# A change to a kernel

A Trainium2 kernel in raw Bass. Each change is traced through the code before it is run; then its result is given, and at the end why.

## The inputs

From the reference program:

~~~python
D_MODEL = 1024
BATCH = 1
SEQ = 128
DEPTH = 1
DEC_BATCH = 1
DEC_SEQ = 2048
PAST_LEN = 128
GRID_W = 64
D_MIX = D_MODEL
D_RNN = D_MIX // 2
D_HY = D_MIX - D_RNN
N_RNN_HEADS = 8
RNN_HEAD_DIM = D_RNN // N_RNN_HEADS
RG_CONV_W = 4
RG_C = 8.0
HY_CONV_W = 3
HY_ORDER = 2
HY_BANDS = 16
HY_EMB = 1 + 2 * HY_BANDS
HY_FH = 64
HY_DECAY_TARGET = 1e-2
HY_DECAY_PCT_SHORT = 0.3
HY_DECAY_PCT_LONG = 1.5
D_FF = ((8 * D_MODEL // 3 + 127) // 128) * 128
FFN_CONV_W = 3
D_IN = 2 * D_RNN + 3 * D_HY
N_MOD = 6
EPS = 1e-6
kernel_name = 'hymba_rglru_hyena_prefix_dit_step'
~~~

The reference program's inputs, by name, type and shape:

~~~text
x_prompt: float32 [1, 128, 1024]
x_sample: float32 [1, 2048, 1024]
state_rglru: float32 [1, 1, 2, 512]
c: float32 [1, 1024]
c_ctx: float32 [1024]
w_ada: float32 [1, 1024, 6144]
b_ada: float32 [1, 6144]
g_norm1: float32 [1, 1024]
g_norm2: float32 [1, 1024]
w_in: float32 [1, 1024, 2560]
rg_conv_w: float32 [1, 4, 512]
rg_conv_b: float32 [1, 512]
rg_gate_w: float32 [1, 2, 2, 8, 64, 64]
rg_gate_b: float32 [1, 2, 2, 512]
rg_a: float32 [1, 2, 512]
hy_conv_w: float32 [1, 3, 1536]
hy_conv_b: float32 [1, 1536]
hf_w1: float32 [1, 33, 64]
hf_b1: float32 [1, 64]
hf_w2: float32 [1, 64, 64]
hf_b2: float32 [1, 64]
hf_w3: float32 [1, 64, 2048]
hf_freq: float32 [1, 2, 64]
hy_bias: float32 [1, 2, 512]
g_rnn_out: float32 [1, 512]
g_hy_out: float32 [1, 512]
w_out: float32 [1, 1024, 1024]
w_up: float32 [1, 1024, 5632]
ffn_conv_w: float32 [1, 3, 3, 2816]
ffn_conv_b: float32 [1, 2816]
w_down: float32 [1, 2816, 1024]
g_final: float32 [1024]
~~~

## The kernel

This version passes the check below. Parts that the changes do not touch are left out, as marked.

~~~python
import math
from contextlib import ExitStack
import numpy as np
import concourse.bass as bass
from concourse import mybir
from concourse.alu_op_type import AluOpType as ALU
F32 = mybir.dt.float32
F32R = mybir.dt.float32r
ACT = mybir.ActivationFunctionType
P = 128
D_MODEL = 1024
KM = D_MODEL // P
SEQ_LAT, SEQ_CTX = 2048, 128
T = SEQ_LAT + SEQ_CTX
# ... lines 15 to 18 left out
D_FF = 2816
KF = D_FF // P
# ... lines 21 to 28 left out
TOKEN_BLOCKS = [(0, 448), (448, 448), (896, 448), (1344, 448), (1792, 384)]
NB = len(TOKEN_BLOCKS)
# ... lines 31 to 33 left out
POS_BLOCKS = [(s, min(512, POS - s)) for s in range(0, POS, 512)]
# ... lines 35 to 67 left out
def norm_semaphores(sem):
    names = ["x_loaded0", "x_loaded1", "x_loaded2", "squared", "folded", "summed", "mean_ready", "inverse_ready", "root_ready",
             "rstd_ready", "scaled_ready", "hi_ready", "lo_ready"]
# ... lines 71 to 91 left out
def norm_wait(engine, nb, name, count):
    engine.wait_ge(nb["sems"][name], nb["start"][name] + count)
# ... lines 94 to 101 left out
def norm_scalar(nc, act, nb, shift, xh):
# ... lines 103 to 113 left out
    def high(b, k):
        s, w = NORM_BLOCKS[b]
        m = LAT if s < CTX_AT else CTX
        n = KM * b + k
        norm_wait(act, nb, "scaled_ready", n + 1)
        scaled = nb["scaled"][:, n % SCALED_SLOTS, :w]
        if shift is None:
            hi = nc.scalar.activation(xh[:, k, s:s + w], scaled, ACT.Copy)
        else:
            hi = nc.scalar.activation(xh[:, k, s:s + w], scaled, ACT.Identity, bias=shift[:, k, m:m + 1])
        norm_inc(hi, nb, "hi_ready")
# ... lines 125 to 129 left out
    for b in range(NNB):
        for k in range(KM):
# ... lines 132 to 134 left out
            high(b, k)
            if b + 1 < NNB and k == 5:
                root(b + 1)
def norm_vector(nc, dve, nb, scale, shift, xh, xl):
# ... lines 139 to 147 left out
    def scaled(b, k):
# ... lines 149 to 153 left out
        if n >= SCALED_SLOTS:
            norm_wait(dve, nb, "lo_ready", n - SCALED_SLOTS + 1)
# ... lines 156 to 158 left out
    def low(b, k):
        s, w = NORM_BLOCKS[b]
        m = LAT if s < CTX_AT else CTX
        n = KM * b + k
        norm_wait(dve, nb, "hi_ready", n + 1)
        value, hi = nb["scaled"][:, n % SCALED_SLOTS, :w], xh[:, k, s:s + w].bitcast(F32)
        if shift is None:
            lo = nc.vector.tensor_tensor(xl[:, k, s:s + w], value, hi, ALU.subtract)
        else:
            lo = nc.vector.scalar_tensor_tensor(out=xl[:, k, s:s + w], in0=value, scalar=shift[:, k, m:m + 1],
                                                in1=hi, op0=ALU.add, op1=ALU.subtract)
        norm_inc(lo, nb, "lo_ready")
    inverse(0)
    lag = SCALED_SLOTS - 2
    for n in range(KM * NNB + lag):
        if n < KM * NNB:
            scaled(n // KM, n % KM)
        if n >= lag:
            low((n - lag) // KM, (n - lag) % KM)
# ... lines 178 to 196 left out
def norm_tensor(pe, nb, ones, ident, first_product):
# ... lines 198 to 222 left out
    for b in range(NNB):
        if b + 1 < NNB:
            spread(b + 1)
        if sum(TOKEN_BLOCKS[done]) <= 256 * b:
# ... lines 227 to 230 left out
    for i in range(done, NB):
        first_product(i)
def wait_for_block(pe, nb, i):
    norm_wait(pe, nb, "lo_ready", KM * -(-sum(TOKEN_BLOCKS[i]) // 256))
def weight_buffers(sb, sem, zero, tag):
    return {
        "zero": zero[:].unsqueeze(2).broadcast_to([P, KM, P]),
        "whole": sb(tag + "_w_whole", [P, KM, P], F32),
        "hi": sb(tag + "_w_hi", [P, 2, KM, P], F32R),
        "lo": sb(tag + "_w_lo", [P, 2, KM, P], F32R),
        "loaded": sem(f"{tag}_w_loaded"),
        "hi_ready": sem(f"{tag}_w_hi_ready"),
        "ready": sem(f"{tag}_w_ready"),
        "block_done": sem(f"{tag}_block_done"),
    }
def weight_split(nc, pool, wb, n, u, first=False):
    pool.wait_ge(wb["loaded"], n * 16 + 16)
    if not first:
        pool.wait_ge(wb["block_done"], (n - 1) * NB)
    nc.gpsimd.tensor_tensor(wb["hi"][:, u], wb["whole"][:], wb["zero"], ALU.add).then_inc(wb["hi_ready"], 1)
    pool.wait_ge(wb["hi_ready"], n + 1)
    nc.gpsimd.tensor_tensor(wb["lo"][:, u], wb["whole"][:], wb["hi"][:, u].bitcast(F32),
                            ALU.subtract).then_inc(wb["ready"], 1)
def norm_and_weight_splits(nc, pool, nb, wb, units, zeroed=None, zero_ready=None):
    for b in range(NNB):
        norm_gpsimd(nc, pool, nb, b)
        if b in (0, 3):
            weight_split(nc, pool, wb, b // 3, b // 3, first=True)
    if zeroed is not None:
        norm_wait(pool, nb, "summed", NNB)
        nc.gpsimd.memset(zeroed[:], 0.0).then_inc(zero_ready, 1)
    with pool.Fori(1, units // 2) as pair:
        for u in range(2):
            weight_split(nc, pool, wb, pair * 2 + u, u)
def product_block(pe, out, wb, u, xh, xl, s, w):
# ... lines 266 to 270 left out
    last.then_inc(wb["block_done"], 1)
def modulation(nc, sem, d, keep):
# ... lines 273 to 278 left out
    SLOTS = 8
    with ExitStack() as ctx:
# ... lines 281 to 310 left out
        with nc.Block() as block:
# ... lines 312 to 430 left out
            def _(pool):
# ... lines 432 to 437 left out
                for n, (layer, b) in enumerate(flat):
                    pool.wait_ge(counted, n + 1)
                    count = turns[:, n % SLOTS, :POS_BLOCKS[b][1]]
                    nc.gpsimd.tensor_scalar(count, count, -round_magic, None, ALU.add).then_inc(turns_done, 1)
                pool.wait_ge(filled, FILLED["act_c"])
            @block.tensor
            def _(pe):
# ... lines 445 to 455 left out
                for n, (layer, b) in enumerate(flat):
# ... lines 457 to 459 left out
                    if layer == 1:
                        pe.wait_ge(sine_done, flat.index((0, b)) + 1)
# ... lines 462 to 472 left out
def in_proj(nc, sem, d, keep):
    with ExitStack() as ctx:
# ... lines 475 to 499 left out
        wb = weight_buffers(sb, sem, keep["zero"], "in")
# ... lines 501 to 522 left out
        with nc.Block() as block:
            @block.sync
            def _(sp):
# ... lines 526 to 538 left out
                sp.wait_ge(wb["ready"], 1)
# ... lines 540 to 544 left out
                for n in range(N_IN):
# ... lines 546 to 552 left out
                    if n + 2 < N_IN:
                        sp.wait_ge(wb["ready"], n + 2)
# ... lines 555 to 568 left out
            def _(act):
                def evict(n):
                    kind, _ = UNITS[n]
                    if kind == "y":
                        if stores_before(n):
                            act.wait_ge(result_stored, 16 * stores_before(n))
                        for b, (s, w) in enumerate(TOKEN_BLOCKS):
                            act.wait_ge(wb["block_done"], n * NB + b + 1)
                            nc.scalar.activation(result[:, s:s + w], banks[:, b, :w],
                                                 ACT.Gelu_apprx_tanh).then_inc(bank_free, 1)
                        act.wait_ge(bank_free, n * NB + NB)
# ... lines 580 to 585 left out
                    for b, (s, w) in enumerate(TOKEN_BLOCKS):
                        act.wait_ge(wb["block_done"], n * NB + b + 1)
# ... lines 588 to 592 left out
                def gates(ct, direction):
                    job = 2 * ct + direction
                    root = (forward_h, backward_h)[direction]
                    if direction:
                        act.wait_ge(input_ready, job)
                    elif ct:
                        act.wait_ge(mixed_stored, 16 * ct)
                    for gate in range(2):
                        at = gb0 + (2 * direction + gate) * CT + ct
                        for b, (s, w) in enumerate(TOKEN_BLOCKS):
                            n = gate_number(ct, direction, gate, b)
                            act.wait_ge(gate_mm, n + 1)
                            if gate == 0:
                                to = root[:, s:s + w]
                            elif direction == 0:
                                to = gated_x[:, s:s + w]
                            else:
                                to = gate_i[:, b % 2, :w]
                                if ct * NB + b >= 2:
                                    act.wait_ge(x_gated, ct * NB + b - (b >= 2) * 1 if b >= 2 else ct * NB)
                            nc.scalar.activation(to, norm_banks[:, n % 3, :w], ACT.Sigmoid,
                                                 bias=params[:, at:at + 1]).then_inc(gate_done, 1)
                    at = direction * CT + ct
                    act.wait_ge(gate_done, gate_number(ct, direction, 1, 0))
                    if job:
                        act.wait_ge(scanned, 2 * job)
                    nc.scalar.activation(decay, root, ACT.Exp, scale=keep["nsp8"][:, at:at + 1]).then_inc(decay_done, 1)
                    act.wait_ge(decay_done, 2 * job + 1)
                    nc.scalar.activation(root, root, ACT.Tanh, scale=keep["sp4"][:, at:at + 1]).then_inc(decay_done, 1)
                    act.wait_ge(decay_done, 2 * job + 2)
                    nc.scalar.activation(root, root, ACT.Sqrt).then_inc(root_done, 1)
# ... lines 624 to 630 left out
            def _(dve):
                own = Steps(dve, tap_done)
                def convolve(n):
                    kind, tile = UNITS[n]
                    channel, first_tap, y = (tile, 0, x) if kind == "x" else (CT + tile, 1, result)
                    dve.wait_ge(bank_free, n * NB + NB)
# ... lines 637 to 658 left out
                def scan(ct, direction):
# ... lines 660 to 667 left out
                    else:
                        dve.wait_ge(x_gated, NB * (ct + 1))
# ... lines 670 to 715 left out
            def _(pe):
                def first_product(b):
                    s, w = TOKEN_BLOCKS[b]
                    if b == 0:
                        pe.wait_ge(wb["ready"], 1)
                    wait_for_block(pe, nb, b)
                    product_block(pe, banks[:, b, :w], wb, 0, xh, xl, s, w)
                def unit(n):
                    pe.wait_ge(wb["ready"], n + 1)
                    for b, (s, w) in enumerate(TOKEN_BLOCKS):
                        pe.wait_ge(bank_free, (n - 1) * NB + b + 1)
# ... lines 727 to 772 left out
def hyena(nc, sem, d, keep, finished):
    with ExitStack() as ctx:
# ... lines 775 to 785 left out
        gates = sb("hy_gates", [P, T])
# ... lines 787 to 826 left out
        with nc.Block() as block:
            @block.sync
            def _(sp):
# ... lines 830 to 842 left out
                def load_gates(ct, order):
                    sp.dma_start(gates[:], d["pre"][ct + (1 + order) * CT]).then_inc(gates_loaded, 16)
# ... lines 845 to 893 left out
            def _(pe):
                def batch(stage, j, ct, order, turn, f_turn):
# ... lines 896 to 929 left out
                    elif stage == "turn_back":
                        if j == 0:
                            pe.wait_ge(out["first"], turn * 8 + 8)
# ... lines 933 to 1046 left out
            def _(act):
                def batch(stage, j, ct, order, turn, f_turn):
# ... lines 1049 to 1051 left out
                    if stage == "turn_rows":
                        act.wait_ge(mm[stage], turn * 4 + j + 1)
                        nc.scalar.activation(rows[:, 4 * j:4 * j + 4].rearrange("p q c -> p (q c)"), bank,
                                             ACT.Copy).then_inc(out[stage], 1)
# ... lines 1056 to 1062 left out
                    elif stage == "f_first":
                        act.wait_ge(mm[stage], f_turn * 8 + j + 1)
                        nc.scalar.activation(
                            f_by_channel[:, :, 8 * j:8 * j + 8].rearrange("p r (q b) -> p r q b", b=2),
                            filtered.rearrange("p (q r b) -> p r q b", q=4, b=2), ACT.Copy).then_inc(out[stage], 1)
                    elif stage == "second":
# ... lines 1069 to 1074 left out
                        nc.scalar.activation(to[0:64], bank[64:128], ACT.Copy)
                        nc.scalar.activation(to[64:128], bank[0:64], ACT.Copy).then_inc(swap_ready, 1)
                    elif stage == "back1":
                        act.wait_ge(mm[stage], turn * 8 + j + 1)
                        nc.scalar.activation(spectrum_c[:, 8 * j:8 * j + 8, :].rearrange("p r b -> p (r b)"), bank,
                                             ACT.Copy).then_inc(out[stage], 1)
                    elif stage == "f_second":
                        act.wait_ge(mm[stage], f_turn * 8 + j + 1)
                        to = f_re[:, 4 * j:4 * j + 4].rearrange("p q c -> p (q c)")
                        nc.scalar.activation(to[0:64], filtered[0:64], ACT.Copy)
                        last = nc.scalar.activation(to[64:128], filtered[0:64], ACT.Copy).then_inc(re_ready, 1)
                        if j == 0:
                            act.wait_ge(re_ready, f_turn * 9 + 1)
                            nc.scalar.activation(f_re[96:97, 0], filtered[96:97, 0:P], ACT.Copy).then_inc(re_ready, 1)
                    elif stage == "ctx_turn":
                        act.wait_ge(mm[stage], turn + 1)
                        nc.scalar.activation(ctx_rows[:], ctx_bank[:, 0, :P], ACT.Copy).then_inc(out[stage], 1)
                    elif stage == "ctx_filter":
                        act.wait_ge(mm[stage], f_turn + 1)
                        nc.scalar.activation(ctx_f[:, 0], ctx_bank[:, 0, 0:P], ACT.Copy)
                        nc.scalar.activation(ctx_f[:, 1], ctx_bank[:, 0, P:2 * P], ACT.Copy)
                        nc.scalar.activation(ctx_f[:, 2], ctx_bank[:, 0, 0:P], ACT.Copy).then_inc(ctx_copied, 1)
                        act.wait_ge(ctx_copied, f_turn * 2 + 1)
                        nc.scalar.activation(ctx_f[0:1, 2], ctx_f[0:1, 1], ACT.Copy).then_inc(ctx_copied, 1)
                        act.wait_ge(ctx_copied, f_turn * 2 + 2)
                        nc.scalar.activation(ctx_f[0:1, 1], ctx_f[0:1, 1], ACT.Copy, scale=0.0).then_inc(out[stage], 1)
                    elif stage == "ada":
# ... lines 1102 to 1104 left out
                        nc.scalar.activation(ada_rows[:], ada_sums, ACT.Copy).then_inc(out[stage], 1)
                each_turn(act, batch)
            @block.gpsimd
            def _(pool):
# ... lines 1109 to 1113 left out
                def batch(stage, j, ct, order, turn, f_turn):
# ... lines 1115 to 1120 left out
                    elif stage == "back2":
# ... lines 1122 to 1126 left out
                        nc.gpsimd.tensor_tensor(view(z[:, :SEQ_LAT]), gated[:, j % 2].rearrange("p (m b) -> p m b", b=8),
                                                view(gates[:, :SEQ_LAT]), ALU.mult).then_inc(out[stage], 1)
                each_turn(pool, batch)
            @block.vector
            def _(dve):
                def batch(stage, j, ct, order, turn, f_turn):
                    at = CONV_CHAIN.index((stage, j)) if (stage, j) in CONV_CHAIN else 0
                    bank = conv_bank[:, at % 4, :]
                    filtered = filter_bank[:, FILTER_CHAIN.index((stage, j)) % 3] if (stage, j) in FILTER_CHAIN else None
# ... lines 1136 to 1158 left out
                    elif stage == "taps":
                        if turn is None:
# ... lines 1161 to 1208 left out
                    elif stage == "ctx_back":
# ... lines 1210 to 1214 left out
                        nc.vector.tensor_tensor(z[:, CTX_AT:], ctx_tmp[:, 0], gates[:, CTX_AT:],
# ... lines 1216 to 1232 left out
def taps_done(turn):
    return 2 * CT if isinstance(turn, int) and turn == 2 * CT - 1 else turn + 2
def f_order(order, turn):
    return 0 if turn is None else 1 - order
# ... lines 1237 to 1243 stand in the diff
        last = pe.matmul(bank[:, n * P:n * P + P], column(n).broadcast_to([P, P]), ident[:], start=True, stop=True)
    return last
def out_and_up(nc, sem, d, keep, finished):
    pitch = GRID_W + 2
    with ExitStack() as ctx:
# ... lines 1249 to 1251 left out
        xh_first, xl_first = (sb(q + "_first", [P, DIRECT, KM, P], F32R) for q in ("xh2", "xl2"))
# ... lines 1253 to 1256 left out
        xn = sb("normed", [P, 4, KM, P])
        columns_o, columns_x = sb("out_columns", [P, 2, 2]), sb("up_columns", [P, 1])
        banks = ctx.enter_context(nc.psum_tensor("out_up_banks", [P, 8, 512], F32))
        wb = weight_buffers(sb, sem, keep["zero"], "up")
# ... lines 1261 to 1267 left out
        xh_rest, xl_rest = (sb(q + "_rest", [P, TT - DIRECT, KM, P], F32R) for q in ("xh2", "xl2"))
        def in_tile(first, rest, t):
            return first[:, t] if t < DIRECT else rest[:, t - DIRECT]
        def in_block(first, rest, b, k):
            start, count = UP_BLOCKS[b]
            if start < DIRECT:
                return first[:, start:start + count, k]
            return rest[:, start - DIRECT:start - DIRECT + count, k]
# ... lines 1276 to 1278 left out
        factor_bank, gate_bank = banks[:, 0:5], banks[:, 5:7]
# ... lines 1280 to 1285 left out
        r_out, h_out, gated, added = (sem("out_" + q) for q in ("r_scaled", "h_added", "gated", "x_added"))
        x_loaded = [sem(f"residual_loaded{u}") for u in range(3)]
        x_stored = [sem(f"x1_stored{u}") for u in range(3)]
        x_squared, x_mean, x_root, x_rstd, x_scaled, x_turned = (sem("up_x_" + q) for q in (
            "squared", "mean", "root", "rstd", "scaled", "turned"))
        lower_ready, upper_ready = sem("normed_lower_ready"), sem("normed_upper_ready")
        xn_stored = [sem(f"normed_stored{u}") for u in range(2)]
        xn_loaded = [sem(f"normed_loaded{u}") for u in range(4)]
        hi_ready, lo_ready = sem("up_x_hi_ready"), sem("up_x_lo_ready")
        line_filled, grid_filled, tap_done = sem("line_filled"), sem("grid_filled"), sem("up_tap_done")
        gate_out, factor_free, conv_ready, gelu_ready, h_ready, h_stored = (
            sem("up_" + q) for q in ("gate_out", "factor_free", "conv_ready", "gelu_ready", "h_ready", "h_stored"))
        params, mod, ident, ones = (keep[q] for q in ("params", "mod", "ident", "ones"))
        shift, scale = mod[:, SHIFT2:SHIFT2 + KM, :], keep["scale2"]
        go0, fw0, fb0 = PARAMS["go"][0], PARAMS["ffn_w"][0], PARAMS["ffn_b"][0]
# ... lines 1301 to 1308 stand in the diff
        with nc.Block() as block:
            @block.sync
            def _(sp):
                def load_w(k):
# ... lines 1313 to 1321 left out
                def load_x(t):
                    if t >= 3:
                        sp.wait_ge(x_scaled, t - 2)
                        sp.wait_ge(x_stored[t % 3], 16 * (t // 3))
                    sp.dma_start(x[:, t % 3], d["x_rows"][t]).then_inc(x_loaded[t % 3], 16)
                def store_x(t):
# ... lines 1328 to 1334 stand in the diff
                    if t >= DIRECT + 2:
                        sp.wait_ge(xn_stored[t % 2], 16 * ((t - DIRECT) // 2))
# ... lines 1337 to 1349 stand in the diff
                load_o(1)
                for k in range(2, KM):
                    load_w(k)
                    if k < 5:
                        load_x(k - 2)
                for t in range(TT + 1):
                    if t + 2 < TT:
                        load_o(t + 2)
                    if t:
                        store_x(t - 1)
                    if 3 <= t + 2 < TT:
                        load_x(t + 2)
# ... lines 1362 to 1377 stand in the diff
                        sp.wait_ge(wb["ready"], f * 2 + u)
                        sp.dma_start(wb["whole"][:], d["w_up"][f * 2 + u]).then_inc(wb["loaded"], 16)
                    sp.wait_ge(h_ready, f)
                    sp.dma_start(d["hidden_ff"][f - 1], h[:]).then_inc(h_stored, 16)
                sp.wait_ge(h_ready, KF)
                sp.dma_start(d["hidden_ff"][KF - 1], h[:]).then_inc(h_stored, 16)
                sp.wait_ge(h_stored, 16 * (KF + 1))
                for u in range(3):
                    sp.wait_ge(x_stored[u], 16 * len(range(u, TT, 3)))
            @block.scalar
            def _(act):
                def split_w(k):
                    act.wait_ge(out_w_loaded[k % 2], 16 * (k // 2 + 1))
                    nc.scalar.activation(w_hi[:, k], w_whole[:, k % 2], ACT.Copy,
                                         scale=params[:, go0 + k:go0 + k + 1]).then_inc(out_w_hi, 1)
                def split_o(t):
                    if t < TT:
# ... lines 1395 to 1397 left out
                        nc.scalar.activation(oh[:, t % 2], o[:, t % 2], ACT.Copy).then_inc(o_hi, 1)
# ... lines 1399 to 1405 left out
                def scale_r(t, n):
                    if t < TT:
# ... lines 1408 to 1411 left out
                        nc.scalar.activation(flat[:, t % 2, 512 * n:512 * n + 512], acc[:, (4 * t + n) % 5], ACT.Copy,
                                             scale=columns_o[:, t % 2, 0:1]).then_inc(r_out, 1)
                def square_x(t):
                    act.wait_ge(added, t + 1)
                    if t:
                        act.wait_ge(x_scaled, t)
# ... lines 1418 to 1421 left out
                def scale_x(t):
                    act.wait_ge(x_rstd, t + 1)
                    nc.scalar.activation(flat[:, t % 2], x[:, t % 3], ACT.Copy, scale=columns_x[:]).then_inc(x_scaled, 1)
                def lower(t):
                    m, slot = which(t), xn_slot(t)
                    act.wait_ge(x_turned, t + 1)
                    if t >= DIRECT + 4:
                        act.wait_ge(xn_stored[t % 2], 16 * ((t - 4 - DIRECT) // 2 + 1))
                    elif t >= 4:
                        act.wait_ge(lo_ready, t - 3)
                    for k in range(KM // 2):
                        last = nc.scalar.activation(xn[:, slot, k], turned_banks[:, 0, k * P:k * P + P], ACT.Identity,
                                                    bias=shift[:, k, m:m + 1], scale=scale[:, k, m:m + 1])
                    last.then_inc(lower_ready, 1)
                def high(t, again=False):
                    if again:
                        n = t - DIRECT
                        act.wait_ge(xn_loaded[n % 4], 16 * (n // 4 + 1))
                        if t == DIRECT:
                            act.wait_ge(acc_done, 4 * TT)
# ... lines 1442 to 1451 stand in the diff
                            if m == LAT:
                                y = at // GRID_W + 1
                                last = nc.scalar.activation(grid[:, y:y + width // GRID_W, 1:1 + GRID_W],
                                                            source.rearrange("p (y x) -> p y x", x=GRID_W), ACT.Copy)
                            else:
                                last = nc.scalar.activation(line[:, 1:1 + SEQ_CTX], source, ACT.Copy)
                        last.then_inc(gate_out, 1)
                    act.wait_ge(conv_ready, f + 1)
                    nc.scalar.activation(h[:], h[:], ACT.Gelu_apprx_tanh).then_inc(gelu_ready, 1)
# ... lines 1461 to 1467 left out
                for n in range(2):
                    nc.scalar.activation(gate[:, LAT, 512 * n:512 * n + 512], acc[:, 2 * n], ACT.Copy)\
                      .then_inc(gate_copied, 1)
                for t in range(TT + 1):
# ... lines 1472 to 1479 left out
                    if t == TT:
                        for again in range(DIRECT, DIRECT + 3):
                            high(again, True)
                    if t:
                        lower(t - 1)
                        if t - 1 < DIRECT:
# ... lines 1486 to 1497 stand in the diff
                    pool.wait_ge(o_hi, t + 1)
                    if t >= 2:
                        pool.wait_ge(acc_done, 4 * (t - 1))
# ... lines 1501 to 1514 left out
                for t in range(TT):
                    split_o(t)
                    if t == 9:
                        weight_split(nc, pool, wb, 0, 0, first=True)
                    if t == 12:
                        weight_split(nc, pool, wb, 1, 1, first=True)
                pool.wait_ge(gated, TT)
                nc.gpsimd.memset(grid[:], 0.0).then_inc(grid_filled, 1)
                with pool.Fori(1, KF) as pair:
                    for u in range(2):
                        weight_split(nc, pool, wb, pair * 2 + u, u)
            @block.tensor
            def _(pe):
                def statistics(t):
                    if t < TT:
# ... lines 1530 to 1535 left out
                def turn(t):
                    pe.wait_ge(x_scaled, t + 1)
                    if t:
                        pe.wait_ge(lower_ready, t)
                        pe.wait_ge(upper_ready, t)
# ... lines 1541 to 1544 left out
                def accumulate(t, which_half, n):
                    a = 4 * t + 2 * which_half + n
                    if a >= 5:
                        before, i = divmod(a - 5, 4)
                        if i < 2:
                            pe.wait_ge(r_out, 2 * before + i + 1)
                        else:
                            pe.wait_ge(h_out, 2 * before + i - 1)
# ... lines 1553 to 1562 left out
                def product(out, b, u):
                    first, count = UP_BLOCKS[b]
                    out = out[:, :count * P].rearrange("p (t n) -> p t n", n=P)
                    parts = [(wb["hi"], xh_first, xh_rest), (wb["hi"], xl_first, xl_rest), (wb["lo"], xh_first, xh_rest)]
                    for k in range(KM):
                        for j, (weight, value, rest) in enumerate(parts):
                            last = pe.matmul(out, weight[:, u, k], in_block(value, rest, b, k),
                                             start=(k == 0 and j == 0), stop=(k == KM - 1 and j == 2))
                    last.then_inc(wb["block_done"], 1)
                def gates(f, u):
                    for b in range(NB):
                        pe.wait_ge(gate_out, f * NB + max(2, b + 1))
                        product(gate_bank[:, b % 2], b, u)
# ... lines 1576 to 1582 left out
                for t in range(TT):
                    pe.wait_ge(o_hi, t + 1)
                    pe.wait_ge(o_lo, t + 1)
                    accumulate(t, 0, 0)
                    accumulate(t, 0, 1)
                    accumulate(t, 1, 0)
                    statistics(t + 1)
                    if t:
# ... lines 1591 to 1608 stand in the diff
                    pe.wait_ge(wb["ready"], f * 2 + 2)
                    for b in range(NB):
                        pe.wait_ge(factor_free, (f - 1) * NB + (b + 1))
                        product(factor_bank[:, b], b, 1)
            @block.vector
            def _(dve):
# ... lines 1615 to 1635 left out
                def add_h(t, n):
                    at = flat[:, t % 2, 512 * n:512 * n + 512]
                    dve.wait_ge(acc_done, 4 * t + n + 3)
                    dve.wait_ge(r_out, 2 * t + n + 1)
                    nc.vector.scalar_tensor_tensor(out=at, in0=acc[:, (4 * t + 2 + n) % 5],
                                                   scalar=columns_o[:, t % 2, 1:2], in1=at,
                                                   op0=ALU.mult, op1=ALU.add).then_inc(h_out, 1)
                def residual(t):
                    dve.wait_ge(h_out, 2 * t + 2)
# ... lines 1645 to 1648 left out
                def upper(t):
                    m, slot = which(t), xn_slot(t)
                    dve.wait_ge(x_turned, t + 1)
                    if t >= DIRECT + 4:
                        dve.wait_ge(xn_stored[t % 2], 16 * ((t - 4 - DIRECT) // 2 + 1))
                    elif t >= 4:
                        dve.wait_ge(hi_ready, t - 3)
                    for k in range(KM // 2, KM):
                        at = (k - KM // 2) * P
# ... lines 1658 to 1666 stand in the diff
                for n in range(2):
                    nc.vector.tensor_copy(gate[:, CTX, 512 * n:512 * n + 512], acc[:, 2 * n + 1]).then_inc(gate_copied, 1)
                for k in range(KM):
                    split_w(k)
# ... lines 1671 to 1674 left out
                for t in range(TT + 1):
                    if t:
                        rstd_x(t - 1)
                    if t < TT:
                        add_h(t, 0)
                    mean_o(t + 1)
# ... lines 1681 to 1687 stand in the diff
                            low(t - 1)
                    if t < TT:
# ... lines 1690 to 1698 stand in the diff
                    for n, (dy, dx) in enumerate(taps):
                        weight = params[:, bass.ds(f + (fw0 + n * KF), 1)]
                        y = h[:, :SEQ_LAT].rearrange("p (y x) -> p y x", x=GRID_W)
                        window = grid[:, dy:dy + GRID_H, dx:dx + GRID_W]
                        if n == 0:
                            last = nc.vector.tensor_scalar(y, window, weight, params[:, bass.ds(f + fb0, 1)],
                                                           ALU.mult, ALU.add)
                        else:
                            last = nc.vector.scalar_tensor_tensor(out=y, in0=window, scalar=weight, in1=y,
                                                                  op0=ALU.mult, op1=ALU.add)
                        if dy == 1:
                            y, window = h[:, CTX_AT:], line[:, dx:dx + SEQ_CTX]
                            if dx == 0:
                                last = nc.vector.tensor_scalar(y, window, weight, params[:, bass.ds(f + fb0, 1)],
                                                               ALU.mult, ALU.add)
                            else:
                                last = nc.vector.scalar_tensor_tensor(out=y, in0=window, scalar=weight, in1=y,
                                                                      op0=ALU.mult, op1=ALU.add)
                        if n < len(taps) - 1:
                            own.done(last)
                            own.wait()
                        else:
                            last.then_inc(conv_ready, 1)
# ... lines 1722 to 1735 stand in the diff
    with ExitStack() as ctx:
        def sb(name, shape, dt=F32):
            return ctx.enter_context(nc.sbuf_tensor(name, shape, dt))
        WIDE = 3 * P
        wh, wl = sb("down_hi", [P, KF, D_MODEL], F32R), sb("down_lo", [P, KF, D_MODEL], F32R)
# ... lines 1741 to 1746 left out
        banks = ctx.enter_context(nc.psum_tensor("down_banks", [P, 8, 512], F32))
# ... lines 1748 to 1758 left out
        steps = [(g, k) for g in range(len(DOWN_GROUPS)) for k in range(KF)]
        CTX_SPREAD, LAT_SPREAD = 3, 1
        def tokens(g):
            first, count = DOWN_ORDER[DOWN_GROUPS[g][0]], len(DOWN_GROUPS[g])
            if g == 0:
                return [(0, (TT - 1) * P, P), (P, 0, 2 * P)]
            return [(0, first * P, count * P)]
        def width(g):
            return len(DOWN_GROUPS[g]) * P
        def h_count(slot, n):
            return 16 * sum(len(tokens(steps[i][0])) for i in range(slot, n + 1, 3))
        def wait_for_step(engine, n):
            g, k = steps[n]
            if k == KF - 1:
# ... lines 1773 to 1777 left out
        with nc.Block() as block:
            @block.sync
            def _(sp):
# ... lines 1781 to 1797 left out
                for k in range(KF):
                    load_w(k)
                    load_h(k)
                sp.wait_ge(w_ready, KF)
                for i in range(4):
                    load_x(i)
                for n in range(KF, len(steps)):
# ... lines 1805 to 1817 left out
            def _(pe):
                pair = banks.rearrange("p (s n) c -> p s (n c)", n=2)
                spread_columns(pe, pair[:, 3], lambda i: mod[:, GATE2 + i, CTX:CTX + 1], ident, KM).then_inc(spread, 1)
                spread_columns(pe, pair[:, 2], lambda i: params[:, gf0 + i:gf0 + i + 1], ident, KM).then_inc(spread, 1)
                for n, (g, k) in enumerate(steps):
# ... lines 1823 to 1825 left out
                    for at, i in enumerate(DOWN_GROUPS[g]):
# ... lines 1827 to 1836 left out
                        for half in range(2):
                            cols = slice(512 * half, 512 * half + 512)
                            for j, (v, weight) in enumerate(((hh, wh), (hh, wl), (hl, wh))):
                                last = pe.matmul(banks[:, 2 * slot + half], v[:, n % 2, at * P:at * P + P],
                                                 weight[:, k, cols], start=(k == 0 and j == 0),
                                                 stop=(k == KF - 1 and j == 2))
                        if k == KF - 1:
                            last.then_inc(tile_done, 1)
                    if k < KF - 1:
                        last.then_inc(k_done, 1)
                    if g == 0 and k == 0:
                        pe.wait_ge(copied, 4)
                        spread_columns(pe, pair[:, 3], lambda i: mod[:, GATE2 + i, LAT:LAT + 1], ident, KM).then_inc(spread, 1)
            @block.scalar
            def _(act):
                def split_w(k):
                    act.wait_ge(w_loaded[k % 3], 16 * (k // 3 + 1))
                    nc.scalar.activation(wh[:, k], x[:, k % 3], ACT.Copy).then_inc(w_hi, 1)
                def h_high(n):
# ... lines 1856 to 1859 left out
                    nc.scalar.activation(hh[:, n % 2, :width(g)], h[:, n % 3, :width(g)], ACT.Copy).then_inc(h_hi, 1)
# ... lines 1861 to 1869 left out
                for half in range(2):
                    nc.scalar.activation(gain[:, 512 * half:512 * half + 512], banks[:, 4 + half], ACT.Copy).then_inc(copied, 1)
                for k in range(KF):
                    split_w(k)
                    h_high(k)
                for n in range(KF, len(steps)):
# ... lines 1876 to 1885 left out
            def _(dve):
# ... lines 1887 to 1924 left out
                for k in range(KF):
                    split_w(k)
                    h_low(k)
                for n in range(KF, len(steps)):
# ... lines 1929 to 1939 left out
def latent_tables():
    b = np.arange(64)
    first, filter_first = np.zeros((32, 4, 32, 2, 4)), np.zeros((64, 2, 32, 2, 2))
    for k in range(32):
        re = unit_root(b * k, 64).real
        im = unit_root(b * k, 64).imag if k else unit_root(b * 32, 64).real
        for q in range(4):
            first[:, q, k, 0, q], first[:, q, k, 1, q] = re[:32], im[:32]
# ... lines 1948 to 1973 left out
    return (first.reshape(P, 256), filter_first.reshape(P, P), second.reshape(32, P, P).transpose(1, 0, 2),
            back1.reshape(32, P, P).transpose(1, 0, 2), back2.reshape(P, 64))
def context_tables():
# ... lines 1977 to 1980 left out
    forward = np.stack([re, im], 1).reshape(2, P, 2, P)
# ... lines 1982 to 1984 left out
    return forward.transpose(1, 0, 2, 3), np.stack([back_re, back_im], 1)
def filter_tables():
# ... lines 1987 to 1991 left out
    for rt in range(ROW_TILES):
# ... lines 1993 to 2001 left out
        feats[:, rt * P:rt * P + P] = np.concatenate([t[:, None], np.cos(angle), np.sin(angle)], 1).T
        row = np.exp(-t[:, None] * deltas[None, :])
        row[n == length] = 0.0
        decay[:, :, rt, :] = row.reshape(P, CT, P).transpose(1, 0, 2)
# ... lines 2006 to 2034 left out
def columns(a):
    a = np.asarray(a)
    return np.ascontiguousarray(a.reshape(-1, P).T)
def pad_column(a):
    return np.concatenate([np.asarray(a), np.zeros_like(a)], -1)
def units(w, order=None):
    k, n = w.shape
    u = w.reshape(k // P, P, n // P, P).transpose(2, 1, 0, 3)
    return np.ascontiguousarray(u if order is None else u[order])
def layout(x_prompt, x_sample, state_rglru, c, c_ctx, w_ada, b_ada, g_norm1, g_norm2, w_in, rg_conv_w, rg_conv_b,
           rg_gate_w, rg_gate_b, rg_a, hy_conv_w, hy_conv_b, hf_w1, hf_b1, hf_w2, hf_b2, hf_w3, hf_freq, hy_bias,
           g_rnn_out, g_hy_out, w_out, w_up, ffn_conv_w, ffn_conv_b, w_down, g_final):
# ... lines 2047 to 2049 left out
    conv_w = np.concatenate([rg_conv_w[0], np.concatenate([np.zeros((1, 3 * D_HY), f32), hy_conv_w[0]], 0)], 1)
    parts = {
        "g1": columns(g_norm1[0]), "g2": columns(g_norm2[0]), "gf": columns(g_final),
        "go": np.concatenate([columns(g_rnn_out[0]), columns(g_hy_out[0])], 1),
        "cw": np.ascontiguousarray(conv_w.reshape(4, N_CONV, P).transpose(2, 1, 0)).reshape(P, 4 * N_CONV),
        "cb": np.concatenate([columns(rg_conv_b[0]), columns(hy_conv_b[0])], 1),
        "gate_b": columns(rg_gate_b[0]), "rg_a": columns(rg_a[0]), "h0": columns(state_rglru[0, 0]),
        "hy_b": columns(hy_bias[0]), "ffn_w": columns(ffn_conv_w[0]), "ffn_b": columns(ffn_conv_b[0]),
        "mlp_b": columns(np.concatenate([pad_column(hf_b1[0]), pad_column(hf_b2[0])])),
        "mlp_f": columns(pad_column(hf_freq[0])), "ada_b": columns(b_ada[0][ADA_EARLY:]),
    }
    first, filter_first, second, back1, back2 = latent_tables()
    ctx_forward, ctx_back = context_tables()
    feats, decay = filter_tables()
    up = units(w_up[0])
    arrays = {
        "xT": np.concatenate([x_sample[0], x_prompt[0]], 0).T.reshape(KM, P, T),
        "x_rows": np.concatenate([x_sample[0], x_prompt[0]], 0).reshape(TT, P, D_MODEL),
        "cond": np.stack([c[0].reshape(KM, P), c_ctx.reshape(KM, P)], -1).transpose(1, 0, 2),
        "params": np.concatenate([parts[name] for name in PARAMS], 1),
        "ada_bias": np.stack([b_ada[0], b_ada[0]])[:, :ADA_EARLY],
        "w_ada": w_ada[0][:, :ADA_EARLY].reshape(KM, P, -1, 512).transpose(2, 1, 0, 3),
        "w_ada_late": w_ada[0][:, ADA_EARLY:].reshape(KM, P, LATE_TILES, P).transpose(2, 1, 0, 3),
        "w_in": units(w_in[0], order_in),
        "gate_w": rg_gate_w[0].reshape(4, CT, 2, 64, 64).transpose(1, 2, 3, 0, 4),
        "mlp_w1": hf_w1[0], "mlp_w2": hf_w2[0],
        "mlp_w3": hf_w3[0].reshape(64, 2, 2, CT, P).transpose(3, 2, 0, 1, 4).reshape(CT, P, 2, P),
        "w_out": w_out[0].reshape(KM, P, D_MODEL),
        "w_up": np.concatenate([up[:1], up[KF:KF + 1], np.stack([up[KF + 1:], up[1:KF]], 1).reshape(-1, P, KM, P)]),
        "w_down": w_down[0].reshape(KF, P, D_MODEL),
        "ident": np.eye(P, dtype=f32), "feats": feats, "decay": decay,
        "first_table": first.astype(f32), "filter_first_table": filter_first.astype(f32), "second_table": second.astype(f32), "back1_table": back1.astype(f32),
        "back2_table": back2.astype(f32), "ctx_forward_table": ctx_forward.astype(f32),
        "ctx_back_table": ctx_back.astype(f32),
    }
    return {name: np.ascontiguousarray(a) for name, a in arrays.items()}
SCRATCH = {"pre": [N_IN - CT, P, T], "mixed": [KM, P, T], "x1": [TT, P, D_MODEL], "normed": [TT, P, KM, P], "hidden_ff": [KF, P, T], "hidden": [HY_FH, POS]}
OUTPUTS = {"y": [TT, P, D_MODEL], "states": [P, CT, 2]}
def kernel(**inputs):
# ... lines 2089 to 2098 left out
    y = r.results[0]["y_out"].reshape(T, D_MODEL)
    states = r.results[0]["states_out"].transpose(2, 1, 0).reshape(1, 1, 2, D_RNN)
    return (np.ascontiguousarray(y[SEQ_LAT:])[None], np.ascontiguousarray(y[:SEQ_LAT])[None],
            np.ascontiguousarray(states))
~~~

## The check

Each version is built for the chip and then run in the instruction-level simulator with its race detector on. The run must end, and the outputs must be finite and agree with the reference within bounds. A version can fail by a data race, a semaphore race, a deadlock, NaN or inf, wrong values, a read of memory that it has not written, or a refusal by the build. The simulator fills memory that was never written with NaN and refuses most reads of bytes that still belong to an earlier tile. The race detector takes semaphore waits and drains, with what follows from them, as order. Queue order serves between TensorE's matmuls and transposes, except in the row-tile case below; on another engine it does not order a compute instruction's write after an earlier compute instruction's read, whatever the distance. It also counts as data races, when nothing orders them, two engines on one PSUM bank and 32-partition quadrant, reads included; two matmuls from different row tiles of one tiling mode into one bank and quadrant; and two Pool instructions in which different Q7 cores both read or both write the same 16 partitions, the cores being counted from each operand's start partition. A wait on an engine's compute instruction covers its earlier compute instructions. Most reads of SBUF or PSUM bytes last written under another tensor's name are refused, padding included.

## Change 1, to the kernel above

~~~diff
--- before.py
+++ after.py
@@ -1237,7 +1237,10 @@
 def f_ct(order, turn, ct):
     return 0 if turn is None else ct + order
 TT = T // P
-DIRECT = 4
+DIRECT, KEPT = 4, TT - 2
+GATE, FACTOR = 0, 1
+FIRST_BLOCKS = [(FACTOR, 0), (GATE, 0), (FACTOR, 1)] + [(GATE, b) for b in range(1, 5)]\
+    + [(FACTOR, b) for b in range(2, 5)]
 UP_BLOCKS = [(0, 4), (4, 4), (8, 4), (12, 3), (15, 2)]
 def spread_columns(pe, bank, column, ident, tiles):
     for n in range(tiles):
@@ -1301,8 +1304,19 @@
         taps = [(dy, dx) for dy in range(3) for dx in range(3)]
         def which(t):
             return CTX if t == TT - 1 else LAT
-        def xn_slot(t, again=False):
-            return (TT + t - DIRECT if again else t) % 4
+        def xn_slot(t):
+            return t % 4
+        def reloaded(t):
+            n = (t - DIRECT) % 4
+            if n % 2:
+                return x[:, 2 if n == 1 else 0].rearrange("p (k c) -> p k c", c=P)
+            return xn[:, 1 if n == 0 else 2]
+        def normed(t):
+            return reloaded(t) if DIRECT <= t < KEPT else xn[:, xn_slot(t)]
+        def block_count(f, unit, b):
+            if isinstance(f, int):
+                return FIRST_BLOCKS.index((unit, b)) + 1
+            return f * 2 * NB + (unit * NB + b + 1)
         def block_parts(b):
             first, count = UP_BLOCKS[b]
             return segments(first * P, count * P)
@@ -1328,7 +1342,7 @@
                     sp.wait_ge(added, t + 1)
                     sp.dma_start(d["x1"][t], x[:, t % 3]).then_inc(x_stored[t % 3], 16)
                 def store_xn(t):
-                    if t < DIRECT:
+                    if t < DIRECT or t >= KEPT:
                         return
                     sp.wait_ge(lower_ready, t + 1)
                     sp.wait_ge(upper_ready, t + 1)
@@ -1337,13 +1351,17 @@
                     sp.dma_start(d["normed"][t], xn[:, xn_slot(t)]).then_inc(xn_stored[t % 2], 16)
                 def load_xn(t):
                     n = t - DIRECT
-                    if n < 4:
-                        s = TT - 4 + n
-                        sp.wait_ge(xn_stored[s % 2], 16 * ((s - DIRECT) // 2 + 1))
-                    else:
+                    if n >= 4:
                         sp.wait_ge(hi_ready, t - 3)
                         sp.wait_ge(lo_ready, t - 3)
-                    sp.dma_start(xn[:, xn_slot(t, True)], d["normed"][t]).then_inc(xn_loaded[n % 4], 16)
+                    elif n % 2:
+                        s = 14 + n // 2
+                        sp.wait_ge(x_scaled, s + 1)
+                        sp.wait_ge(x_stored[s % 3], 16 * (s // 3 + 1))
+                    else:
+                        s = 13 + n // 2
+                        sp.wait_ge(xn_stored[s % 2], 16 * ((s - DIRECT) // 2 + 1))
+                    sp.dma_start(reloaded(t), d["normed"][t]).then_inc(xn_loaded[n % 4], 16)
                 load_w(0)
                 load_o(0)
                 load_w(1)
@@ -1362,16 +1380,14 @@
                     if t >= 2:
                         store_xn(t - 2)
                     if t == TT - 1:
-                        load_xn(DIRECT)
+                        for again in range(DIRECT, DIRECT + 4):
+                            load_xn(again)
                     if t == 8:
                         sp.dma_start(wb["whole"][:], d["w_up"][0]).then_inc(wb["loaded"], 16)
                     if t == 11:
                         sp.wait_ge(wb["ready"], 1)
                         sp.dma_start(wb["whole"][:], d["w_up"][1]).then_inc(wb["loaded"], 16)
-                load_xn(DIRECT + 1)
-                load_xn(DIRECT + 2)
-                store_xn(TT - 1)
-                for t in range(DIRECT + 3, TT):
+                for t in range(DIRECT + 4, KEPT):
                     load_xn(t)
                 with sp.Fori(1, KF) as f:
                     for u in range(2):
@@ -1442,10 +1458,10 @@
                     else:
                         act.wait_ge(lower_ready, t + 1)
                         act.wait_ge(upper_ready, t + 1)
-                    nc.scalar.activation(in_tile(xh_first, xh_rest, t), xn[:, xn_slot(t, again)], ACT.Copy).then_inc(hi_ready, 1)
-                def tile(f, gate_unit):
+                    nc.scalar.activation(in_tile(xh_first, xh_rest, t), normed(t), ACT.Copy).then_inc(hi_ready, 1)
+                def tile(f):
                     for b in range(NB):
-                        act.wait_ge(wb["block_done"], f * 2 * NB + (gate_unit * NB + b + 1))
+                        act.wait_ge(wb["block_done"], block_count(f, GATE, b))
                         start = UP_BLOCKS[b][0] * P
                         for at, width, m in block_parts(b):
                             source = gate_bank[:, b % 2, at - start:at - start + width]
@@ -1486,12 +1502,12 @@
                             high(t - 1)
                 act.sem_inc(gate_out, 2)
                 for t in range(DIRECT + 3, TT):
-                    high(t, True)
+                    high(t, t < KEPT)
                 act.wait_ge(line_filled, 1)
                 act.wait_ge(grid_filled, 1)
-                tile(0, 1)
+                tile(0)
                 with act.Fori(1, KF) as f:
-                    tile(f, 0)
+                    tile(f)
             @block.gpsimd
             def _(pool):
                 def split_o(t):
@@ -1591,18 +1607,20 @@
                         turn(t - 1)
                     accumulate(t, 1, 1)
                 pe.wait_ge(wb["ready"], 1)
-                for b in range(NB):
-                    first, count = UP_BLOCKS[b]
-                    pe.wait_ge(lo_ready, first + count)
-                    pe.wait_ge(r_out, 2 * TT)
-                    pe.wait_ge(h_out, 2 * TT - (b in (0, 1)) * 1)
-                    product(factor_bank[:, b], b, 0)
-                    if b == 0:
+                for unit, b in FIRST_BLOCKS:
+                    pe.wait_ge(lo_ready, sum(UP_BLOCKS[b]))
+                    if unit == FACTOR:
+                        pe.wait_ge(r_out, 2 * TT)
+                        pe.wait_ge(h_out, 2 * TT - (b in (0, 1)) * 1)
+                        product(factor_bank[:, b], b, 0)
+                    else:
+                        pe.wait_ge(lower_ready, TT)
+                        pe.wait_ge(upper_ready, TT)
+                        pe.wait_ge(wb["ready"], 2)
+                        pe.wait_ge(gate_out, max(2, b + 1))
+                        product(gate_bank[:, b % 2], b, 1)
+                    if (unit, b) == FIRST_BLOCKS[0]:
                         turn(TT - 1)
-                pe.wait_ge(lower_ready, TT)
-                pe.wait_ge(upper_ready, TT)
-                pe.wait_ge(wb["ready"], 2)
-                gates(0, 1)
                 with pe.Fori(1, KF) as f:
                     pe.wait_ge(wb["ready"], f * 2 + 1)
                     gates(f, 0)
@@ -1658,9 +1676,9 @@
                         last = nc.vector.tensor_scalar(xn[:, slot, k], turned_banks[:, 1, at:at + P],
                                                        scale[:, k, m:m + 1], shift[:, k, m:m + 1], ALU.mult, ALU.add)
                     last.then_inc(upper_ready, 1)
-                def low(t, again=False):
+                def low(t):
                     dve.wait_ge(hi_ready, t + 1)
-                    nc.vector.tensor_tensor(in_tile(xl_first, xl_rest, t), xn[:, xn_slot(t, again)],
+                    nc.vector.tensor_tensor(in_tile(xl_first, xl_rest, t), normed(t),
                                             in_tile(xh_first, xh_rest, t).bitcast(F32),
                                             ALU.subtract).then_inc(lo_ready, 1)
                 dve.wait_ge(gate_spread, 4)
@@ -1681,7 +1699,7 @@
                     rstd_o(t + 1)
                     if t == TT:
                         for again in range(DIRECT, DIRECT + 3):
-                            low(again, True)
+                            low(again)
                     if t:
                         upper(t - 1)
                         if t - 1 < DIRECT:
@@ -1690,9 +1708,9 @@
                         add_h(t, 1)
                         residual(t)
                 for t in range(DIRECT + 3, TT):
-                    low(t, True)
+                    low(t)
                 dve.sem_inc(h_stored, 16)
-                def tile(f, factor_unit):
+                def tile(f):
                     own = Steps(dve, tap_done, f * (len(taps) - 1))
                     dve.wait_ge(gate_out, f * NB + (2 + NB))
                     dve.wait_ge(h_stored, f * 16 + 16)
@@ -1722,14 +1740,14 @@
                     dve.wait_ge(gelu_ready, f + 1)
                     for b, (first, count) in enumerate(UP_BLOCKS):
                         s, w = first * P, count * P
-                        dve.wait_ge(wb["block_done"], f * 2 * NB + (factor_unit * NB + b + 1))
+                        dve.wait_ge(wb["block_done"], block_count(f, FACTOR, b))
                         nc.vector.tensor_tensor(h[:, s:s + w], h[:, s:s + w], factor_bank[:, b, :w],
                                                 ALU.mult).then_inc(factor_free, 1)
                     dve.wait_ge(factor_free, f * NB + NB)
                     dve.sem_inc(h_ready, 1)
-                tile(0, 0)
+                tile(0)
                 with dve.Fori(1, KF) as f:
-                    tile(f, 1)
+                    tile(f)
 DOWN_ORDER = [TT - 1] + list(range(TT - 1))
 DOWN_GROUPS = [range(s, min(s + 3, TT)) for s in range(0, TT, 3)]
 def ffn_down(nc, sem, d, keep):
~~~

### Trace

1. Hunks in order.
- Constants: `KEPT` = 15 (TT = 17). `FIRST_BLOCKS` has ten entries: F0, G0, F1, G1, G2, G3, G4, F2, F3, F4.
- Helpers: `xn_slot(t)` is t % 4. `reloaded` uses xn[1], x[2], xn[2], x[0] for n % 4 = 0..3. `normed` picks the operand. `block_count` gives thresholds of `wb["block_done"]`.
- `store_xn` skips tiles 15 and 16. `load_xn` has new waits and destinations.
- SP issues loads 4..7 at t = 16, then 8..14. The store of tile 16 is gone.
- ACT `high` reads `normed(t)`. `tile(f)` waits by `block_count`. Tiles 15 and 16 go through the non-again branch.
- PE: the first unit pair is interleaved over `factor_bank` and `gate_bank`.
- DVE: `low` reads `normed(t)`, and the multiply waits by `block_count`.

2. Stores and kept slots. Tiles 13, 14, 15, 16 sit in xn slots 1, 2, 3, 0. Does any reload hit slot 3 or 0? `reloaded` names only xn[1] and xn[2], so the kept tiles survive. `lower(16)` waits xn_stored[0] >= 16*5; stores 4, 6, 8, 10, 12 are five. `lower(15)` waits xn_stored[1] >= 64; stores 5, 7, 9, 11 are four. Both thresholds stand without the dropped stores.

3. First loads. Load 4 into xn[1]: s = 13, xn_stored[1] >= 80, stores 5, 7, 9, 11, 13, so tile 13 is out. Load 6 into xn[2]: s = 14, xn_stored[0] >= 96, six stores, the last being 14, issued by `store_xn(14)` at t = 16 before the loads. The source normed[4] is complete: `store_xn(14)` waits xn_stored[0] >= 80 on SP. normed[5] is covered by load 4's wait of 80.

4. Loads into x. Load 5 into x[2]: x_scaled >= 15 closes `scale_x(14)`, and x_stored[2] >= 80 closes stores 2, 5, 8, 11, 14. Load 7 into x[0]: x_scaled >= 16 and x_stored[0] >= 96 close tile 15. The last `load_x` is tile 16 into x[1], so neither slot gets another residual tile. Could SP stall on itself here? `store_x(15)` is issued at t = 16 before these waits, and x tile 16 was loaded at t = 14. Nothing SP owes later feeds `scale_x(15)`. No cycle appears.

5. Might a later tensor be laid over x? The allocation of x is left out. The old code let the x1 store of tile 16 run with no wait on x_stored before the very end, while `h` and `xh_rest` were already being written. The printed lines give no sign of an overlay, and nothing more can be told.

6. Later loads. t = 8 waits hi_ready and lo_ready >= 5 and overwrites tile 4's xn[1]. t = 11 waits 8 and overwrites tile 7's x[0]. t = 14 waits 11 and overwrites tile 10's xn[2]. xn_loaded[2] >= 48 for tile 14 (n = 10) matches loads 6, 10, 14. Shapes: x[:, u] is 1024 columns, viewed [P, 8, 128], equal to normed[t]. Legal for DMA, ACT and DVE.

7. Tiles 15 and 16 in `high` wait lower_ready and upper_ready >= 16 and 17. hi_ready still rises in tile order 0..16. `low` waits hi_ready t + 1, and through it inherits the load and the acc_done wait.

8. PE order against the evictions. block_done values: F0 1, G0 2, F1 3, G1 4, G2 5, G3 6, G4 7, F2 8, F3 9, F4 10. `block_count` returns just these, and for f >= 1 gives f*10 + b + 1 for the gate and f*10 + 5 + b + 1 for the factor, as in `gates(f, 0)` followed by the factor loop. G2 reuses gate bank 0 under gate_out >= 3, that is the seed of 2 plus the eviction of G0. G0 waits lower_ready and upper_ready 17, and turn(16) follows F0, so that wait can be met. ACT's `tile(0)` follows all `high` calls, which need no product. No deadlock.

9. Who else counts block_done? Pool's `weight_split`: `pool.wait_ge(wb["block_done"], (n - 1) * NB)` followed by writes to `wb["hi"][:, u]` and `wb["lo"][:, u]`. The diff does not touch it. First trip of `pool.Fori(1, KF)`: n = 2, u = 0, threshold 5. With the old order, the first five increments were F0..F4, every reader of half 0. With the new order five is reached at G2. F2, F3 and F4 still call `product(factor_bank[:, b], b, 0)`, which reads `weight[:, 0, k]` from hi and lo.

10. Does another wait hold Pool back? `loaded` >= 48 needs w_up[2]. SP loads it once ready >= 2, in its Fori after load 14, which needs only lo_ready 11. `gated` >= TT and the grid memset are earlier work. Nothing there depends on F2..F4. Does another wait push F2 after Pool's write? F2 waits lo_ready 12, r_out 34 and h_out 34; G3 and G4 wait lo_ready, wb ready 2 and gate_out. None involves the split of n = 2, whose completion is ready = 3. So Pool's write and PE's reads of half 0 are unordered either way.

11. Remaining trips. n = 3, u = 1 waits 10, which follows all of the first pair. n = 4, u = 0 waits 15, but the readers of half 0 for f = 1 are now the gate blocks, done at 11..15, as before. Only the first reuse is broken.

12. Weighing. The slot moves, the counts and the PE order hold in the printed lines. The reuse of weight half 0 at block_done 5 is open on every schedule: Pool may write w_up[2] while F2..F4 of unit 0 are still due. Finite weights would also give wrong factor values, but the unordered write and read of `wb["hi"]`/`wb["lo"]` half 0 is what the detector meets first. The forecast is a data race between Pool's `weight_split` and PE's late factor products.

Verdict before the run: it fails with a data race (chance of passing: 4 in 100).

### Result

The version failed with a data race.

~~~text
RaceCondition: Single-core race (core 0)
READ(up_w_hi) without proper synchronization with prior op WRITE(up_w_hi) which is Pool instruction #294, but this READ is only synchronized with Pool instructions through #293.
Prior Instruction I-10401 :  PL TensorTensor wait:S[up_block_done]>=R[Pool_tmp_10398] out=[dt.float32r@up_w_hi_set:[[2048, 128], [1, 1024]]] in=[dt.float32@up_w_whole_set:[[1024, 128], [1, 1024]], dt.float32@zero_set:[[1, 128], [0, 8], [0, 128]]] op=AluOpType.add  update:S[up_w_hi_ready]++1
Current Instruction I-11829 :  PE Matmult wait:S[out_h_added]>=34 out=[dt.float32@out_up_banks_set+1024:[[4096, 128], [1, 512]]] in=[dt.float32r@xh2_rest_set+4096:[[13312, 128], [1024, 4], [1, 128]], dt.float32r@up_w_hi_set:[[2048, 128], [1, 128]]] start_tensor_calc=True stop_tensor_calc=False tile_size=(128, 128) tile_position=(0, 0) 
~~~

## Trying a fix

Steps 9 and 10 found it. I-10401 is Pool's `wb["hi"]` write for n = 2; I-11829, at bank offset 1024 with rest offset 4096 and wait 34, is F2 reading half 0. A repair must hold n = 2 until block_done 10, locally, because `in_proj` shares `weight_split`.

~~~diff
--- before.py
+++ after.py
@@ -1537,4 +1537,5 @@
                 pool.wait_ge(gated, TT)
                 nc.gpsimd.memset(grid[:], 0.0).then_inc(grid_filled, 1)
+                pool.wait_ge(wb["block_done"], 2 * NB)
                 with pool.Fori(1, KF) as pair:
                     for u in range(2):
~~~

Count 10 is F4, the last reader of half 0, so both split writes of n = 2 follow F2 to F4. The later thresholds 10, 15 and 20 already fit. The wait stands after the grid memset, which the gate evictions need, and no first-pair product needs ready 3, so no cycle appears. What remains is a fault the first one hid, such as an unprinted tensor laid over the reused slots of `x`. Chance of passing: 88 in 100.

The patched version passed the check.

The pass confirms that the added order removes the reported race and exposes no second fault; the patched version was not run on a chip. The patch cures it: ten is exactly the last half-0 reader. It gives up any overlap of split n = 2 with the late factor blocks. The "must" and "locally" of the try are too strong: a threshold for n = 2 raised inside `weight_split`, or an order with F0 to F4 among the first five products, would close the race too. That `in_proj` shares this helper rests on left-out lines, though it printedly uses `weight_buffers`.

## Why change 1 failed

A wait for a count frees a buffer for its next write only if each earlier reader lies within that count or is ordered before the write by something else. The rule comes from the code. Before the change `(n - 1) * NB` was safe for n = 2 because all factor blocks of the first pair came first.

A chip could be harmed too (not run): the Trainium skill's big picture page says engines run in parallel and synchronize only through semaphores, so late factor blocks could use the wrong weights.

The trace in hindsight. The forecast of the data race was right, and steps 9 and 10 decided it.

One slip, without effect: step 8 says that the `high` calls need no product. `high(16)` waits for `lower(16)`, which waits for `turn(16)`, and PE issues that after F0. F0 waits for none of these, so there is still no cycle.

Step 5 rests on left-out allocation lines. The patched version keeps the slot moves, the reloads into `x` and the block order, so the simulator's pass settles the doubts of steps 2 to 8 there, not on the chip.

To carry over. When a change reorders the products that increment one shared counter, recheck every wait on that counter, including those in helpers outside the diff such as `weight_split`, and list which readers of the buffer each threshold now covers.
